# A change to a kernel

A Trainium2 kernel in raw Bass. Each change is traced through the code before it is run; then its result is given, and at the end why.

## The inputs

From the reference program:

~~~python
D_MODEL = 1024
BATCH = 1
SEQ = 512
DEPTH = 1
DEC_BATCH = 1
DEC_SEQ = 32
PAST_LEN = 1024
CHUNK = 64
Q_BLOCK = 128
EPS = 1e-6
GLA_HEADS = 4
GLA_DK = D_MODEL // 2 // GLA_HEADS
GLA_DV = D_MODEL // GLA_HEADS
GLA_RANK = 16
GLA_TAU = 16.0
GLA_CHUNK = 64
DIFF_HEADS = 8
DIFF_DH = D_MODEL // DIFF_HEADS // 2
DIFF_DV = 2 * DIFF_DH
N_GROUPS = 4
EXPERTS_PER_GROUP = 4
N_EXPERTS = N_GROUPS * EXPERTS_PER_GROUP
TOP_K = 2
D_EXPERT = 512
EXPERT_BLOCK = 128
GLA_QK = GLA_HEADS * GLA_DK
GLA_V = GLA_HEADS * GLA_DV
DIFF_QK = DIFF_HEADS * 2 * DIFF_DH
DIFF_V = DIFF_HEADS * DIFF_DV
IN_SIZES = (GLA_QK, GLA_QK, GLA_V, GLA_V, GLA_RANK, DIFF_QK, DIFF_QK, DIFF_V, D_MODEL, D_MODEL)
D_IN = sum(IN_SIZES)
kernel_name = "gla_diffattn_hmoe_streaming_step"
~~~

The reference program's inputs, by name, type and shape:

~~~text
x_prompt: float32 [1, 512, 1024]
x_sample: float32 [1, 32, 1024]
cache_k: float32 [1, 1, 1024, 8, 128]
cache_v: float32 [1, 1, 1024, 8, 128]
state_gla: float32 [1, 1, 4, 128, 256]
norm_mix: float32 [1, 1024]
w_in: float32 [1, 1024, 8208]
w_decay: float32 [1, 16, 512]
b_decay: float32 [1, 512]
gla_norm: float32 [1, 256]
w_proj_a: float32 [1, 1024, 1024]
lambda_q1: float32 [1, 64]
lambda_k1: float32 [1, 64]
lambda_q2: float32 [1, 64]
lambda_k2: float32 [1, 64]
diff_norm: float32 [1, 128]
w_proj_b: float32 [1, 1024, 1024]
w_out: float32 [1, 1024, 1024]
norm_ffn: float32 [1, 1024]
w_router_group: float32 [1, 1024, 4]
b_router_group: float32 [1, 4]
w_router_expert: float32 [1, 1024, 16]
b_router_expert: float32 [1, 16]
w_gate: float32 [1, 16, 1024, 512]
w_up: float32 [1, 16, 1024, 512]
w_down: float32 [1, 16, 512, 1024]
norm_final: float32 [1024]
~~~

## The kernel

This version passes the check below. Parts that the changes do not touch are left out, as marked.

~~~python
from contextlib import ExitStack
import concourse.bass as bass
from concourse import mybir
ALU = mybir.AluOpType
ACT = mybir.ActivationFunctionType
F32 = mybir.dt.float32
F16 = mybir.dt.float16
I32 = mybir.dt.int32
AX_X = mybir.AxisListType.X
P = 128
D = 1024
KC = D // P
TP = 512
TS = 32
NT = TP + TS
TILES = [(i * P, P) for i in range(TP // P)] + [(TP, TS)]
# ... lines 17 to 22 stand in the diff
RANK = 16
TAU = 16.0
NCH = TP // CHUNK + 1
DH, DVB = 8, 128
# ... lines 27 to 32 left out
MORE = (NT - 1) // CAP
# ... lines 34 to 55 stand in the diff
            elif kind in ("pa", "pb", "wo"):
                eng = "D"
# ... lines 58 to 63 left out
def build(nc, x_prompt, x_sample, cache_k, cache_v, state_gla, norm_mix, w_in, w_decay, b_decay, gla_norm, w_proj_a,
# ... lines 65 to 67 left out
    wtiles, wkinds, units = layout_of_units()
    bank_of = [u % 3 for u in range(len(units))]
# ... lines 70 to 76 stand in the diff
    ctx = ExitStack()
    with ctx:
        def sem(name):
            return ctx.enter_context(nc.semaphore(name))
        def sb(name, shape, dt=F32, stack=ctx):
            return stack.enter_context(nc.sbuf_tensor(name, shape, dt))
        ps = ctx.enter_context(nc.psum_tensor("ps", [P, 8, 512], F32))
# ... lines 84 to 89 left out
        g_mix, g_gla, g_diff, b_dec = small[:, 0:8], small[:, 8:16], small[:, 16:17], small[:, 17:21]
# ... lines 91 to 94 left out
        wr = sb("wr", [P, KC, NG + NE])
        br = sb("br", [P, NG + NE])
        w_code = sb("w_code", [P, KC, RANK])
# ... lines 98 to 147 stand in the diff
        sq2 = sb("sq2", [P, D], stack=merge)
        merge.close()
        dense.close()
# ... lines 151 to 160 left out
        x2 = sb("x2", [P, NTILE, D], stack=ex)
# ... lines 162 to 184 left out
        def rep(ap, axis, n):
            a = ap.unsqueeze(axis)
            shape = list(a.shape)
            shape[axis] = n
            return a.broadcast_to(shape)
# ... lines 190 to 195 left out
        def u_of(kind, nth, a, b):
            return next(u for u, d in enumerate(units) if (d["kind"], d["nth"], d["a"], d["b"]) == (kind, nth, a, b))
        s_x = [sem(f"s_x{i}") for i in range(NTILE)]
        s_small = sem("s_small")
        s_wcode = sem("s_wcode")
# ... lines 201 to 206 left out
        s_h = sem("s_h")
# ... lines 208 to 213 stand in the diff
        s_dec_mm, s_dec_rd = sem("s_dec_mm"), sem("s_dec_rd")
        s_abs, s_ln, s_delta, s_exps = sem("s_abs"), sem("s_ln"), sem("s_delta"), sem("s_exps")
        s_qk = sem("s_qk")
        s_ke_mm, s_ke = sem("s_ke_mm"), sem("s_ke")
# ... lines 218 to 224 left out
        s_dist = sem("s_dist")
# ... lines 226 to 229 left out
        s_pr, s_px, s_pT, s_pvq = sem("s_pr"), sem("s_px"), sem("s_pT"), sem("s_pvq")
# ... lines 231 to 237 stand in the diff
        s_x2 = [sem(f"s_x2_{i}") for i in range(NTILE)]
# ... lines 239 to 252 left out
        s_f, s_fsq, s_frs, s_fo, s_out = sem("s_f"), sem("s_fsq"), sem("s_frs"), sem("s_fo"), [sem("s_out0"), sem("s_out1")]
# ... lines 254 to 277 stand in the diff
        @block.sync
# ... lines 279 to 285 stand in the diff
            sp.wait_ge(s_unit, last_unit + 1)
            def load_expert(e, slot):
                e1 = bass.ds(e, 1)
                sp.dma_start(wg[:, slot], w_gate[0, e1].rearrange("a (c p) n -> p (a c) n", p=P)).then_inc(s_wg[slot], 16)
                sp.dma_start(wu[:, slot], w_up[0, e1].rearrange("a (c p) n -> p (a c) n", p=P)).then_inc(s_wu[slot], 16)
                return w_down[0, e1].rearrange("a (c p) n -> p (a c) n", p=P)
            for e in range(2):
                src = load_expert(e, e)
                sp.dma_start(wd[:, e], src).then_inc(s_wd[e], 16)
            with sp.Fori(0, NE // 2 - 1) as it:
                for k in range(2):
                    sp.wait_ge(s_gu, it * 2 + (k + 1))
                    src = load_expert(it * 2 + (k + 2), k)
# ... lines 299 to 302 left out
            for i in range(NOVF):
                e = sp.value_load(ovi[0:1, 1 + i:2 + i], min_val=0, max_val=NE - 1)
                with sp.If(n_ovf > i):
                    sp.wait_ge(s_gu, NE + i)
                    sp.wait_ge(s_dn, NE + i)
                    src = load_expert(e, 0)
                    sp.dma_start(wd[:, 0], src).then_inc(s_wd[0], 16)
            for i, (t0, n) in enumerate(TILES):
                sp.wait_ge(s_fo, i + 1)
                dst = y_prompt[0, t0:t0 + n] if i < NTILE - 1 else y_sample[0]
# ... lines 313 to 321 left out
        def _(pool):
            steps = [0]
            def step(ins):
                steps[0] += 1
                ins.then_inc(s_pool, 1)
                pool.wait_ge(s_pool, steps[0])
            step(pool.memset(ident[:], 0.0))
# ... lines 329 to 334 stand in the diff
                pool.dma_start(y_rows[CAP * (NE + i):CAP * (NE + i + 1)].rearrange("p (a n) -> p a n", n=256),
                               rep(att[:].rearrange("p h t -> p (h t)"), 1, D // 256)).then_inc(s_zero, 16)
            step(pool.memset(trif[:], 1.0))
            for a in range(2):
                t = trif[64 * a:64 * a + 64, :]
# ... lines 340 to 349 stand in the diff
            pool.wait_ge(s_S, NCH)
            pool.dma_start(new_s_s[0, 0].rearrange("h k v -> k h v"), S[:, 1]).then_inc(s_Sst, 16)
            pool.wait_ge(s_unit, last_pa + 1)
            emptied(pool, last_pa)
            pool.wait_ge(s_Sst, 32)
# ... lines 355 to 378 stand in the diff
                    pool.wait_ge(s_tt, 8 * (h - 1))
# ... lines 380 to 390 stand in the diff
            pool.wait_ge(s_vst, 32)
            for i, (t0, n) in enumerate(TILES):
                src = x_prompt[0, t0:t0 + n] if i < NTILE - 1 else x_sample[0]
                pool.dma_start(x2[0:n, i], src).then_inc(s_x2[i], 16)
            pool.dma_start(gffn[:], norm_ffn.broadcast_to([P, D])).then_inc(s_g, 16)
            pool.dma_start(gfin[:], norm_final.unsqueeze(0).broadcast_to([P, D])).then_inc(s_g, 16)
# ... lines 397 to 400 left out
            step(pool.affine_select(out=upper[:], in_=upper[:], compare_op=ALU.is_gt, fill=0.0, base=0,
                                    pattern=[[1, P]], channel_multiplier=-1))
# ... lines 403 to 434 left out
        def _(act):
            steps = [0]
            def step(ins):
                steps[0] += 1
                ins.then_inc(s_act, 1)
                act.wait_ge(s_act, steps[0])
            for i, (t0, n) in enumerate(TILES):
                src = x_prompt[0, t0:t0 + n] if i < NTILE - 1 else x_sample[0]
                act.dma_start(x0[0:n, i], src).then_inc(s_x[i], 16)
            with nc.allow_non_contiguous_dma("a few parameter columns"):
# ... lines 445 to 451 left out
                act.dma_start(w_code[:], w_in[0, :, C_CODE:C_CODE + RANK].rearrange("(c p) n -> p c n", p=P)).then_inc(s_wcode, 16)
                act.dma_start(w_dec[:], w_decay[0]).then_inc(s_wcode, 16)
                act.dma_start(wr[:, :, 0:NG], w_router_group[0].rearrange("(c p) n -> p c n", p=P)).then_inc(s_wcode, 16)
                act.dma_start(wr[:, :, NG:NG + NE], w_router_expert[0].rearrange("(c p) n -> p c n", p=P)).then_inc(s_wcode, 16)
                act.dma_start(br[:, 0:NG], b_router_group.broadcast_to([P, NG])).then_inc(s_wcode, 16)
                act.dma_start(br[:, NG:NG + NE], b_router_expert.broadcast_to([P, NE])).then_inc(s_wcode, 16)
            act.wait_ge(s_const, 1)
            for i, (t0, n) in enumerate(TILES):
# ... lines 460 to 467 stand in the diff
                    act.activation(code[:].rearrange("r (b t) -> r b t", b=2), ps[0:RANK, 4:6, 0:HALF], ACT.Copy).then_inc(s_code, 1)
                elif what == "dec":
# ... lines 470 to 498 left out
                elif what == "kout":
# ... lines 500 to 503 left out
                    for k in range(2):
                        act.activation(kb_rows[0:n, i % 2, 512 * k:512 * k + 512], ps[0:n, b + k], ACT.Copy).then_inc(s_krow, 1)
                elif what == "attn":
# ... lines 507 to 513 stand in the diff
                    n = TILES[i][1]
# ... lines 515 to 517 left out
                    act.activation(h2T[:, :, 0:n], ps[:, 3:5].rearrange("p b (c t) -> p (b c) t", t=P)[:, :, 0:n], ACT.Copy).then_inc(s_h2T, 1)
            def attention():
# ... lines 520 to 549 left out
                for g in range(2):
# ... lines 551 to 565 left out
                    for b in range(3):
# ... lines 567 to 569 left out
                        if b == 0 and g:
                            act.wait_ge(s_hpv, 4 * g)
                        act.activation(pTs_v[0:rows, 4 * b:4 * b + nb].rearrange("p c q -> p (c q)"),
                                       ps[0:rows, 6 + b % 2, 0:nb * P], ACT.Copy).then_inc(s_spT, 1)
                    head_norm(TS, 0)
            def probs_out(k):
                w = P * (k % 4 + 1)
                act.wait_ge(s_px, k + 1)
# ... lines 578 to 583 stand in the diff
                        act.wait_ge(s_Sst, 32)
# ... lines 585 to 606 stand in the diff
            act.activation(rt[:, 0, 0:NTILE * NG], rt[:, 0, 0:NTILE * NG], ACT.Exp).then_inc(s_ge, 1)
            act.wait_ge(s_ed, 1)
            act.activation(rs[:, 8], rs[:, 8], ACT.Exp).then_inc(s_ee, 1)
            def x_out(e, slot):
                act.wait_ge(s_xt, e + 1)
                act.activation(xgT[:, slot, 0:4].rearrange("p c t -> p (c t)"), ps[:, 4], ACT.Copy).then_inc(s_xtA, 1)
# ... lines 613 to 671 left out
        def _(pe):
# ... lines 673 to 677 left out
            for i, (t0, n) in enumerate(TILES):
                pe.wait_ge(s_h, i + 1)
                if i >= 2:
                    pe.wait_ge(s_hT, i - 1)
# ... lines 682 to 696 stand in the diff
                    if i >= 2:
# ... lines 698 to 703 left out
                elif what == "kend":
                    pe.wait_ge(s_qk, GH)
                    if i >= 4:
                        pe.wait_ge(s_ke, i - 3)
                    transposes(P, [(ps[0:n, 4 + i % 4, P * h:P * h + P], t2[:, h, t0:t0 + n]) for h in range(GH)], s_ke_mm)
                elif what == "gla":
# ... lines 710 to 716 stand in the diff
                    transposes(P, [(ps[0:n, b + h // 4, P * (h % 4):P * (h % 4) + P], kbT[:, h, t0:t0 + n]) for h in range(DH)], s_kx)
                elif what == "attn":
# ... lines 719 to 730 left out
            def gla_tile(i, t0, n):
# ... lines 732 to 738 stand in the diff
                for c in chunks:
                    p0, tc = CHUNK * (c % 2) if i < NTILE - 1 else 0, CHUNK * c
# ... lines 741 to 756 left out
                    for h in range(GH):
# ... lines 758 to 761 left out
                        last = pe.matmul(out, att[rows, h, 0:m], va[rows, i, DV * h:DV * h + DV], start=c == 0, stop=True)
                    last.then_inc(s_o, 1)
# ... lines 764 to 771 stand in the diff
                    w, b = P * (q + 1), 3 + 2 * (k % 2)
# ... lines 773 to 783 left out
                def values(k):
                    h, q = k // 4, k % 4
                    bank = 2 + 5 * (h % 2)
# ... lines 787 to 793 left out
                def out_t(h):
                    pe.wait_ge(s_bo, h + 1)
                    bank = 2 + 5 * (h % 2)
# ... lines 797 to 810 left out
                for g in range(2):
# ... lines 812 to 831 left out
                    for b in range(3):
# ... lines 833 to 838 left out
                        else:
                            transposes(P, [(ps[0:TS, 6, 0:P], scs[:, 0, PAST:PAST + TS])], s_spx)
# ... lines 841 to 850 stand in the diff
                    pe.wait_ge(s_bo, DH + g + 1)
                    transposes(TS, [(ps[:, 0, TS * j:TS * j + TS], ob[0:TS, P * j:P * j + P]) for j in range(4)], s_bx)
# ... lines 853 to 876 stand in the diff
            pe.wait_ge(s_A, 1)
            A = rt[:, 9].rearrange("p (i e) -> p i e", e=NE)
# ... lines 879 to 913 left out
            def count(e, slot):
# ... lines 915 to 949 left out
        def _(dve):
            steps = [0]
            def step(ins):
                steps[0] += 1
                ins.then_inc(s_dve, 1)
                dve.wait_ge(s_dve, steps[0])
            dve.memset(att[:], 0.0).then_inc(s_mz, 1)
            dve.wait_ge(s_small, 16 * 11)
            step(dve.tensor_tensor_reduce(lamt[:, 0], lamt[:, 0], lamt[:, 1], 1.0, 0.0, ALU.mult, ALU.add, lam[:, 0:1]))
            dve.tensor_tensor_reduce(lamt[:, 2], lamt[:, 2], lamt[:, 3], 1.0, 0.0, ALU.mult, ALU.add, lam[:, 1:2]).then_inc(s_lamp, 1)
            step(dve.tensor_scalar(g_diff_s, g_diff, 1.0 - LAM_INIT, None, ALU.mult))
            for i, (t0, n) in enumerate(TILES):
                dve.wait_ge(s_xsq, i + 1)
                step(dve.reciprocal(stat[0:n, 8 + i:9 + i], stat[0:n, 8 + i:9 + i]))
# ... lines 964 to 976 stand in the diff
                if what == "dec":
                    if i < GH:
                        dve.wait_ge(s_abs, i + 1)
                        src = ps[:, 4 + 2 * (i % 2):6 + 2 * (i % 2), 0:HALF]
                        dve.tensor_scalar(bT[:, i].rearrange("p (b t) -> p b t", b=2), src, b_dec[:, i:i + 1], 0.0, ALU.add, ALU.min).then_inc(s_dec_rd, 1)
                    if 1 <= i <= GH:
# ... lines 983 to 988 left out
                        step(dve.tensor_tensor(t2[:, f, 0:TP].rearrange("p (c t) -> p c t", t=CHUNK),
                                               rep(bv[:, :, CHUNK - 1], 2, CHUNK), bv, ALU.subtract))
                        dve.tensor_scalar(t2[:, f, TP:NT], bT[:, f, TP:NT], bT[:, f, NT - 1:NT], -1.0, ALU.subtract, ALU.mult).then_inc(s_delta, 1)
# ... lines 992 to 998 stand in the diff
                        step(dve.tensor_tensor(fmA[:, GH + f], fmA[:, GH + f], t3[:, f], ALU.mult))
                        dve.scalar_tensor_tensor(fmA[:, f], fmA[:, f], DK ** -0.5, t1[:, f], ALU.mult, ALU.mult).then_inc(s_qk, 1)
                elif what == "gla":
                    chunks = [2 * i, 2 * i + 1] if i < NTILE - 1 else [NCH - 1]
                    m = CHUNK if i < NTILE - 1 else TS
                    for c in chunks:
                        p0 = CHUNK * (c % 2) if i < NTILE - 1 else 0
# ... lines 1006 to 1019 left out
                        for h in range(GH):
# ... lines 1021 to 1023 left out
                            else:
                                last = dve.scalar_tensor_tensor(S[:, (c + 1) % 2, h], S_in[:, h] if c == NCH - 1 else S[:, c % 2, h],
                                                                ebl[:, h, c:c + 1], dS, ALU.mult, ALU.add)
                        last.then_inc(s_S, 1)
# ... lines 1028 to 1035 stand in the diff
                    last.then_inc(s_og, 1)
                    dve.wait_ge(s_ox, i + 1)
                    dve.tensor_tensor(fmA[:, :, t0:t0 + n], ps[:, 5:7].rearrange("p b (c t) -> p (b c) t", t=P)[:, :, 0:n],
                                      rep(g_gla, 2, n), ALU.mult).then_inc(s_oaT, 1)
# ... lines 1040 to 1055 left out
            def attention():
# ... lines 1057 to 1103 left out
                for g in range(2):
# ... lines 1105 to 1108 left out
                    for a in range(2):
                        dve.tensor_tensor_reduce(scs[:, a], ps[:, 3 * a:3 * a + 3].rearrange("p b n -> p (b n)")[:, 0:PAST + TS],
                                                 bias_s, 1.0, 3.0e38, ALU.add, ALU.min, att_st[:, g, a:a + 1]).then_inc(s_stt, 1)
# ... lines 1112 to 1115 left out
                    step(dve.tensor_scalar(scs[:, 1], scs[:, 1], st[:, 5:6], None, ALU.mult))
# ... lines 1117 to 1122 stand in the diff
                        dve.wait_ge(s_Sst, 32)
# ... lines 1124 to 1141 stand in the diff
                            emptied(dve, u_of("ga", d["nth"], a, b))
# ... lines 1143 to 1155 stand in the diff
                return rt[:, k, 0:NTILE * n].rearrange("p (i e) -> p i e", e=n)
# ... lines 1157 to 1159 left out
            dve.tensor_tensor(t3d(0, NG), gl, rep(rs[:, 0], 2, NG), ALU.subtract).then_inc(s_gd, 1)
# ... lines 1161 to 1284 left out
def kernel(**inputs):
# ... lines 1286 to 1291 left out
    for name in _INS:
        a = _np.ascontiguousarray(inputs[name])
        arrays[f"in_{name}_dram"] = a
        args.append(nc.dram_tensor(f"in_{name}_dram", a.shape, _mybir.dt.from_np(a.dtype), kind="ExternalInput").ap())
    for i, shape in enumerate(_OUTS):
        args.append(nc.dram_tensor(f"out_{i}_dram", shape, F32, kind="ExternalOutput").ap())
# ... lines 1298 to 1300 left out
~~~

## The check

Each version is built for the chip and then run in the instruction-level simulator with its race detector on. The run must end, and the outputs must be finite and agree with the reference within bounds. A version can fail by a data race, a semaphore race, a deadlock, NaN or inf, wrong values, a read of memory that it has not written, or a refusal by the build. The simulator fills memory that was never written with NaN and refuses most reads of bytes that still belong to an earlier tile. The race detector takes semaphore waits and drains, with what follows from them, as order. Queue order serves between TensorE's matmuls and transposes, except in the row-tile case below; on another engine it does not order a compute instruction's write after an earlier compute instruction's read, whatever the distance. It also counts as data races, when nothing orders them, two engines on one PSUM bank and 32-partition quadrant, reads included; two matmuls from different row tiles of one tiling mode into one bank and quadrant; and two Pool instructions in which different Q7 cores both read or both write the same 16 partitions, the cores being counted from each operand's start partition. A wait on an engine's compute instruction covers its earlier compute instructions. Most reads of SBUF or PSUM bytes last written under another tensor's name are refused, padding included.

## Change 1, to the kernel above

~~~diff
--- before.py
+++ after.py
@@ -17,6 +17,7 @@
 NTILE = len(TILES)
 HALF = NT // 2
 PAST = 1024
+VBUF = 3
 EPS = 1e-6
 CHUNK = 64
 GH, DK, DV = 4, 128, 256
@@ -34,22 +35,27 @@
 NOVF = 2 * NT // CAP
 NBLK = NE + NOVF
 BIG = 1e30
-WC = 512
-RING = 3
+WC = 256
+RING = 2
+SPLIT = ("qa", "ka", "va", "ra", "ga", "qb", "kb", "vb", "gb")
+F32R = mybir.dt.float32r
 C_QA, C_KA, C_VA, C_RA, C_CODE = 0, 512, 1024, 2048, 3072
 C_QB, C_KB, C_VB, C_GA, C_GB = 3088, 4112, 5136, 6160, 7184
 def layout_of_units():
-    tiles = [("w_in", C_QA), ("w_in", C_KA), ("w_in", C_VA), ("w_in", C_VA + WC), ("w_in", C_RA), ("w_in", C_RA + WC),
-             ("w_in", C_GA), ("w_in", C_GA + WC), ("w_proj_a", 0), ("w_proj_a", WC)]
-    tiles += [("w_in", c + n * WC) for c in (C_QB, C_KB, C_VB) for n in range(2)]
-    tiles += [("w_in", C_GB), ("w_proj_b", 0), ("w_in", C_GB + WC), ("w_proj_b", WC), ("w_out", 0), ("w_out", WC)]
-    kinds = ["qa", "ka", "va", "va", "ra", "ra", "ga", "ga", "pa", "pa", "qb", "qb", "kb", "kb", "vb", "vb",
-             "gb", "pb", "gb", "pb", "wo", "wo"]
-    nth = [0, 0, 0, 1, 0, 1, 0, 1, 0, 1, 0, 1, 0, 1, 0, 1, 0, 0, 1, 1, 0, 1]
+    stages = [("qa", "w_in", C_QA, GH * DK), ("ka", "w_in", C_KA, GH * DK), ("va", "w_in", C_VA, GH * DV),
+              ("ra", "w_in", C_RA, GH * DV), ("ga", "w_in", C_GA, D), ("pa", "w_proj_a", 0, D),
+              ("qb", "w_in", C_QB, D), ("kb", "w_in", C_KB, D), ("vb", "w_in", C_VB, D), ("gb", "w_in", C_GB, D),
+              ("pb", "w_proj_b", 0, D), ("wo", "w_out", 0, D)]
+    tiles, kinds, nth = [], [], []
+    for kind, name, col, width in stages:
+        for n in range(width // WC):
+            tiles.append((name, col + n * WC))
+            kinds.append(kind)
+            nth.append(n)
     units, emptied = [], {"A": 0, "D": 0}
     for n, kind in enumerate(kinds):
         token_major = kind in ("va", "ra", "vb", "wo")
-        parts = [(i, 0) for i in range(NTILE)] if token_major else [(f, h) for f in range(4) for h in range(2)]
+        parts = [(i, 0) for i in range(0, NTILE, 2)] if token_major else [(f, h) for f in range(WC // P) for h in range(2)]
         for m, (a, b) in enumerate(parts):
             if kind in ("ra", "ga", "gb"):
                 eng = "A"
@@ -70,7 +76,11 @@
     stage_units = {}
     for u, d in enumerate(units):
         stage_units.setdefault(d["tile"], []).append(u)
-    tiles_of = {k: [n for n, kk in enumerate(wkinds) if kk == k] for k in set(wkinds)}
+    units_of = {}
+    for u, d in enumerate(units):
+        units_of.setdefault(d["kind"], []).append(u)
+    split_at = {n: k for k, n in enumerate(n for n, kind in enumerate(wkinds) if kind in SPLIT)}
+    split_tiles = list(split_at)
     h2_rows = nc.dram_tensor("h2_rows", (NT, D), F32)
     y_rows = nc.dram_tensor("y_rows", (NBLK * CAP, D), F32)
     h2_rows, y_rows = h2_rows.ap(), y_rows.ap()
@@ -98,50 +108,62 @@
         w_dec = sb("w_dec", [RANK, GH * DK])
         dense = ExitStack()
         ring = sb("ring", [P, RING, KC * WC], stack=dense)
-        hT = sb("hT", [P, KC, NT], stack=dense)
+        w_hi = sb("w_hi", [P, 2, KC * WC], F32R, stack=dense)
+        w_lo = sb("w_lo", [P, 2, KC * WC], F32R, stack=dense)
+        decay = ExitStack()
+        bT = sb("bT", [P, GH, NT], stack=decay)
+        t2 = sb("t2", [P, GH, NT], stack=decay)
+        t1 = sb("t1", [P, GH, NT], stack=decay)
+        t3 = sb("t3", [P, GH, NT], stack=decay)
+        decay.close()
         mixT = sb("mixT", [P, KC, NT], stack=dense)
+        low = ExitStack()
+        S = sb("S", [P, 2, GH, DV], stack=low)
+        S_in = sb("S_in", [P, GH, DV], stack=low)
+        kend = sb("kend", [P, NTILE, GH, DK], stack=low)
+        att = sb("att", [P, GH, CHUNK], stack=low)
+        ebl = sb("ebl", [P, GH, NCH], stack=low)
+        keep = sb("keep", [P, NT], stack=low)
+        code = sb("code", [RANK, NT], stack=low)
+        sqa = sb("sqa", [P, DV], stack=low)
+        low.close()
+        qbT = sb("qbT", [P, DH, NT], stack=dense)
+        obT = qbT
+        sgb = sb("sgb", [P, KC, NT], stack=dense)
+        ht = ExitStack()
+        h_hi = sb("h_hi", [P, KC, NT], F32R, stack=ht)
+        h_lo = sb("h_lo", [P, KC, NT], F32R, stack=ht)
         gla = ExitStack()
-        fmA = sb("fmA", [P, 8, NT], stack=gla)
-        code = sb("code", [RANK, NT], stack=gla)
-        va = sb("va", [P, NTILE, GH * DV], stack=gla)
-        ra = sb("ra", [P, NTILE, GH * DV], stack=gla)
-        kend = sb("kend", [P, NTILE, GH, DK], stack=gla)
-        S = sb("S", [P, 2, GH, DV], stack=gla)
-        att = sb("att", [P, GH, CHUNK], stack=gla)
-        ebl = sb("ebl", [P, GH, NCH], stack=gla)
         xa = ExitStack()
         x0 = sb("x0", [P, NTILE, D], stack=xa)
         sq0 = sb("sq0", [P, D], stack=xa)
         xa.close()
-        bT = sb("bT", [P, GH, NT], stack=gla)
-        t1 = sb("t1", [P, GH, NT], stack=gla)
-        t2 = sb("t2", [P, GH, NT], stack=gla)
-        t3 = sb("t3", [P, GH, NT], stack=gla)
-        keep = sb("keep", [P, NT], stack=gla)
-        sqa = sb("sqa", [P, DV], stack=gla)
-        S_in = sb("S_in", [P, GH, DV], stack=gla)
+        va = sb("va", [P, NTILE, GH * DV], stack=gla)
+        ra = sb("ra", [P, NTILE, GH * DV], stack=gla)
+        fmA = sb("fmA", [P, 8, NT], stack=gla)
+        wc_hi = sb("wc_hi", [P, KC, P], F32R, stack=gla)
+        wc_lo = sb("wc_lo", [P, KC, P], F32R, stack=gla)
         gla.close()
         dif = ExitStack()
-        qbT = sb("qbT", [P, DH, NT], stack=dif)
         kbT = sb("kbT", [P, DH, NT], stack=dif)
         vb = sb("vb", [P, NTILE, DH * DVB], stack=dif)
         kb_rows = sb("kb_rows", [P, 2, D], stack=dif)
         dist = sb("dist", [P, TP], stack=dif)
-        dist_s = sb("dist_s", [P, PAST + TS], stack=dif)
         bias = sb("bias", [P, 2, TP + TS // 2], stack=dif)
         slope = sb("slope", [P, 2], stack=dif)
-        kraw = sb("kraw", [P, 2, PAST // P, P], stack=dif)
-        kcT = sb("kcT", [P, 2, PAST], stack=dif)
-        vc = sb("vc", [P, 4, PAST // P, P], stack=dif)
         sc = sb("sc", [P, 2, 2, TP + 16], stack=dif)
         pT = sb("pT", [P, 2, TP], stack=dif)
         att_st = sb("att_st", [P, 2, 8], stack=dif)
         ob = sb("ob", [P, TP], stack=dif)
         dif.close()
+        ht.close()
+        smp = ExitStack()
+        kraw = sb("kraw", [P, 2, PAST // P, P], stack=smp)
+        kcT = sb("kcT", [P, 2, PAST], stack=smp)
+        vc = sb("vc", [P, VBUF, PAST // P, P], stack=smp)
+        dist_s = sb("dist_s", [P, PAST + TS], stack=smp)
+        smp.close()
         merge = ExitStack()
-        sb("qbT_kept", [P, DH, NT], stack=merge)
-        obT = qbT
-        sgb = sb("sgb", [P, 4, NT], stack=merge)
         tmpm = sb("tmpm", [P, 2, HALF], stack=merge)
         h2 = sb("h2", [P, 2, D], stack=merge)
         h2T = sb("h2T", [P, KC, P], stack=merge)
@@ -208,6 +230,8 @@
         s_hx = sem("s_hx")
         s_hT = sem("s_hT")
         s_w = [sem(f"s_w{i}") for i in range(RING)]
+        s_hi, s_lo = sem("s_hi"), sem("s_lo")
+        s_wc_hi, s_wc = sem("s_wc_hi"), sem("s_wc")
         s_unit = sem("s_unit")
         s_ev = {"A": sem("s_evA"), "D": sem("s_evD")}
         s_code_mm, s_code = sem("s_code_mm"), sem("s_code")
@@ -231,7 +255,7 @@
         s_sqr = sem("s_sqr")
         s_bsq, s_brs, s_bo, s_bx, s_obT = sem("s_bsq"), sem("s_brs"), sem("s_bo"), sem("s_bx"), sem("s_obT")
         s_kc = [sem("s_kc0"), sem("s_kc1")]
-        s_vc = [sem(f"s_vc{i}") for i in range(4)]
+        s_vc = [sem(f"s_vc{i}") for i in range(VBUF)]
         s_kcx, s_kcT = sem("s_kcx"), sem("s_kcT")
         s_ssc, s_stt, s_sexp, s_spr = sem("s_ssc"), sem("s_stt"), sem("s_sexp"), sem("s_spr")
         s_spx, s_spT, s_hpv = sem("s_spx"), sem("s_spT"), sem("s_hpv")
@@ -254,24 +278,28 @@
         hooks = {}
         def hook(u, *what):
             hooks.setdefault(u, []).append(what)
-        hook(stage_units[1][-1], "code")
-        va_units = stage_units[2] + stage_units[3]
+        hook(units_of["ka"][-1], "code")
         for f in range(GH + 2):
-            hook(va_units[min(2 * f, len(va_units) - 1)], "dec", f)
+            hook(units_of["va"][2 * f], "dec", f)
         for i in range(NTILE):
-            hook(stage_units[5][i], "kend", i)
-        ga_units = stage_units[6] + stage_units[7]
+            hook(units_of["ra"][6 + i], "kend", i)
+            hook(units_of["ga"][3 * i + 2], "gla", i)
+            hook(units_of["vb"][2 * i + 1], "kout", i)
+        hook(units_of["gb"][-1], "attn")
+        last_wo = [units_of["wo"][-len(TILES[::2]) + i // 2] for i in range(NTILE)]
         for i in range(NTILE):
-            hook(ga_units[3 * i + 2], "gla", i)
-        vb_units = stage_units[14] + stage_units[15]
-        for i in range(NTILE):
-            hook(vb_units[2 * i + 1], "kout", i)
-        hook(vb_units[-1], "attn")
-        for i in range(NTILE):
-            hook(stage_units[21][i], "h2", i)
-            hook(stage_units[21][min(i + 1, NTILE - 1)], "router", i)
-        first_qb, first_gb, last_unit = stage_units[10][0], stage_units[16][0], len(units) - 1
-        last_pa = stage_units[9][-1]
+            hook(last_wo[i], "h2", i)
+            hook(last_wo[min(i + 1, NTILE - 1)], "router", i)
+        first_qb, last_unit = units_of["qb"][0], len(units) - 1
+        last_pa = units_of["pa"][-1]
+        def tile_ring(n):
+            return ring[:, n % RING]
+        def rows_of(dst, d, bank):
+            a, cols = d["a"], slice(WC * d["nth"], WC * d["nth"] + WC)
+            if a < NTILE - 1:
+                return dst[:, a:a + 2, cols], ps[:, bank].rearrange("p (i n) -> p i n", n=WC)
+            p0 = P - TS if d["tile"] in split_at else 0
+            return dst[0:TS, a, cols], ps[p0:p0 + TS, bank, 0:WC]
         def emptied(eng, u):
             eng.wait_ge(s_ev[units[u]["eng"]], units[u]["count"])
         block = ctx.enter_context(nc.Block())
@@ -279,7 +307,9 @@
         def _(sp):
             dram = {"w_in": w_in, "w_proj_a": w_proj_a, "w_proj_b": w_proj_b, "w_out": w_out}
             for n, (name, col) in enumerate(wtiles):
-                if n >= RING:
+                if n - RING in split_at:
+                    sp.wait_ge(s_lo, split_at[n - RING] + 1)
+                elif n >= RING:
                     sp.wait_ge(s_unit, stage_units[n - RING][-1] + 1)
                 src = dram[name][0, :, col:col + WC].rearrange("(c p) n -> p c n", p=P)
                 sp.dma_start(ring[:, n % RING, :].rearrange("p (c n) -> p c n", c=KC), src).then_inc(s_w[n % RING], 16)
@@ -329,6 +359,8 @@
             step(pool.affine_select(out=ident[:], in_=ident[:], compare_op=ALU.not_equal, fill=1.0, base=0,
                                     pattern=[[-1, P]], channel_multiplier=1))
             step(pool.memset(ones[:], 1.0))
+            step(pool.memset(wc_hi[:].bitcast(F32), 0.0))
+            step(pool.memset(wc_lo[:].bitcast(F32), 0.0))
             step(pool.memset(eps[:], EPS))
             pool.wait_ge(s_mz, 1)
             for i in range(NOVF):
@@ -340,10 +372,10 @@
                 step(pool.affine_select(out=t, in_=t, compare_op=ALU.is_ge, fill=0.0, base=0,
                                         pattern=[[1, CHUNK]], channel_multiplier=-1))
             pool.tensor_copy(trimask[:], trif[:]).then_inc(s_const, 1)
-            pool.wait_ge(s_hT, NTILE)
             step(pool.memset(keep[:], 1.0))
             step(pool.memset(keep[:, 0:TP].rearrange("p (c t) -> p c t", t=CHUNK)[:, :, 0:1], 0.0))
             pool.memset(keep[:, TP:TP + 1], 0.0).then_inc(s_const, 1)
+            pool.wait_ge(s_ke_mm, NTILE)
             pool.dma_start(S_in[:], state_gla[0, 0].rearrange("h k v -> k h v")).then_inc(s_sin, 16)
             pool.wait_ge(s_S, NCH - 1)
             pool.dma_start(new_s_p[0, 0].rearrange("h k v -> k h v"), S[:, 0]).then_inc(s_Sst, 16)
@@ -355,24 +387,29 @@
             step(pool.iota(dist[:], pattern=[[-1, TP]], base=TP - P, channel_multiplier=1,
                            allow_small_or_imprecise_dtypes=True))
             for j in range(4):
-                step(pool.iota(dist_s[32 * j:32 * j + 32], pattern=[[-1, PAST + TS]], base=PAST,
-                               channel_multiplier=1, allow_small_or_imprecise_dtypes=True))
                 for g in range(2):
                     step(pool.memset(slope[32 * j:32 * j + 32, g:g + 1], 2.0 ** -(4 * g + j + 1)))
-            pool.memset(att_st[:], 0.0).then_inc(s_dist, 1)
-            def load_cache(h):
-                pool.dma_start(kraw[:, h % 2], cache_k[0, 0, :, h, :].rearrange("(c p) d -> p c d", p=P)).then_inc(s_kc[h % 2], 16)
-                pool.dma_start(vc[:, h % 4], cache_v[0, 0, :, h, :].rearrange("(c p) d -> p c d", p=P)).then_inc(s_vc[h % 4], 16)
-            for h in range(2):
-                load_cache(h)
+            step(pool.memset(att_st[:], 0.0))
             for i, (t0, n) in enumerate(TILES):
                 pool.wait_ge(s_krow, 2 * (i + 1))
                 dst = new_k_p[0, 0, t0:t0 + n] if i < NTILE - 1 else new_k_s[0, 0]
                 pool.dma_start(dst.rearrange("t h d -> t (h d)"), kb_rows[0:n, i % 2]).then_inc(s_kst[i % 2], 16)
-            emptied(pool, vb_units[-1])
-            emptied(pool, vb_units[-2])
+            emptied(pool, units_of["vb"][-1])
+            emptied(pool, units_of["vb"][-2])
             pool.dma_start(new_v_p[0, 0].rearrange("(i p) h d -> p i (h d)", p=P), vb[:, 0:4]).then_inc(s_vst, 16)
             pool.dma_start(new_v_s[0, 0].rearrange("t h d -> t (h d)"), vb[0:TS, 4]).then_inc(s_vst, 16)
+            pool.wait_ge(s_unit, units_of["gb"][-1] + 1)
+            for j in range(4):
+                last = pool.iota(dist_s[32 * j:32 * j + 32], pattern=[[-1, PAST + TS]], base=PAST,
+                                 channel_multiplier=1, allow_small_or_imprecise_dtypes=True)
+            last.then_inc(s_dist, 1)
+            def load_cache(h):
+                pool.dma_start(kraw[:, h % 2], cache_k[0, 0, :, h, :].rearrange("(c p) d -> p c d", p=P)).then_inc(s_kc[h % 2], 16)
+                if h >= VBUF:
+                    pool.wait_ge(s_hpv, h - VBUF + 1)
+                pool.dma_start(vc[:, h % VBUF], cache_v[0, 0, :, h, :].rearrange("(c p) d -> p c d", p=P)).then_inc(s_vc[h % VBUF], 16)
+            for h in range(2):
+                load_cache(h)
             pool.wait_ge(s_bs, 1)
             for h in range(DH):
                 if h >= 2:
@@ -380,11 +417,7 @@
                 pool.tensor_scalar(bias[:, h % 2, 0:TP], dist[:], 2.0 ** -(h + 1), None, ALU.mult).then_inc(s_bias, 1)
             for h in range(2, DH):
                 pool.wait_ge(s_kcx, 2 * (h - 1))
-                pool.dma_start(kraw[:, h % 2], cache_k[0, 0, :, h, :].rearrange("(c p) d -> p c d", p=P)).then_inc(s_kc[h % 2], 16)
-                if h >= 4:
-                    pool.wait_ge(s_hpv, h - 3)
-                pool.dma_start(vc[:, h % 4], cache_v[0, 0, :, h, :].rearrange("(c p) d -> p c d", p=P)).then_inc(s_vc[h % 4], 16)
-            pool.wait_ge(s_unit, first_gb + 1)
+                load_cache(h)
             pool.wait_ge(s_obT, DH + 2)
             for i in range(2):
                 pool.wait_ge(s_kst[i], 16 * ((NTILE + 1 - i) // 2))
@@ -460,8 +493,16 @@
                 act.wait_ge(s_x[i], 16)
                 step(act.activation(sq0[0:n], x0[0:n, i], ACT.Square, accum_out=stat[0:n, i:i + 1]))
                 act.activation(stat[0:n, 8 + i:9 + i], stat[0:n, i:i + 1], ACT.Sqrt, bias=eps[0:n], scale=1.0 / D).then_inc(s_xsq, 1)
+            act.wait_ge(s_wcode, 96)
+            act.activation(wc_hi[:, :, 0:RANK], w_code[:], ACT.Copy).then_inc(s_wc_hi, 1)
             act.wait_ge(s_lamp, 1)
             act.activation(lam[:, 2:4], lam[:, 0:2], ACT.Exp).then_inc(s_lame, 1)
+            def take_apart(n):
+                k = split_at[n]
+                act.wait_ge(s_w[n % RING], 16 * (n // RING + 1))
+                if k >= 2:
+                    act.wait_ge(s_unit, stage_units[split_tiles[k - 2]][-1] + 1)
+                act.activation(w_hi[:, k % 2], tile_ring(n), ACT.Copy).then_inc(s_hi, 1)
             def do(what, i=0):
                 if what == "code":
                     act.wait_ge(s_code_mm, 1)
@@ -507,7 +548,7 @@
                     attention()
                 elif what == "h2":
                     n = TILES[i][1]
-                    emptied(act, stage_units[21][i])
+                    emptied(act, last_wo[i])
                     step(act.activation(sq2[0:n], x2[0:n, i], ACT.Square, accum_out=stat[0:n, 40 + i:41 + i]))
                     act.activation(stat[0:n, 45 + i:46 + i], stat[0:n, 40 + i:41 + i], ACT.Sqrt, bias=eps[0:n], scale=1.0 / D).then_inc(s_2sq, 1)
                 elif what == "router":
@@ -578,6 +619,8 @@
                 if k >= 2:
                     act.wait_ge(s_pvq, k - 1)
                 act.activation(pT[:, k % 2, 0:w], ps[:, k % 2, 0:w], ACT.Copy).then_inc(s_pT, 1)
+            take_apart(0)
+            take_apart(1)
             for u, d in enumerate(units):
                 if d["eng"] == "A":
                     if u == first_qb or (u == first_qb + 1):
@@ -585,22 +628,21 @@
                     act.wait_ge(s_unit, u + 1)
                     kind, a, b, bank = d["kind"], d["a"], d["b"], bank_of[u]
                     if d["token_major"]:
-                        t0, n = TILES[a]
-                        dst = {"va": va, "ra": ra, "vb": vb}[kind][0:n, a, WC * d["nth"]:WC * d["nth"] + WC]
-                        act.activation(dst, ps[0:n, bank], ACT.Silu if kind == "ra" else ACT.Copy).then_inc(s_ev["A"], 1)
+                        dst, src = rows_of({"va": va, "ra": ra, "vb": vb}[kind], d, bank)
+                        act.activation(dst, src, ACT.Silu if kind == "ra" else ACT.Copy).then_inc(s_ev["A"], 1)
                     else:
-                        f = 4 * d["nth"] + a
+                        f = WC // P * d["nth"] + a
                         cols = slice(HALF * b, HALF * b + HALF)
-                        dst = {"qa": fmA[:, f, cols], "ka": fmA[:, GH + a, cols], "ga": mixT[:, f, cols], "qb": qbT[:, f, cols],
-                               "kb": kbT[:, f, cols], "gb": sgb[:, a, cols]}[kind]
-                        if kind == "gb" and d["nth"] == 1:
-                            act.wait_ge(s_ev["D"], units[u_of("pb", 0, a, b)]["count"])
+                        dst = {"qa": fmA[:, f % 8, cols], "ka": fmA[:, (GH + f) % 8, cols], "ga": mixT[:, f, cols], "qb": qbT[:, f, cols],
+                               "kb": kbT[:, f, cols], "gb": sgb[:, f, cols]}[kind]
                         if kind in ("ga", "gb"):
                             act.activation(dst, ps[:, bank, 0:HALF], ACT.Sigmoid).then_inc(s_ev["A"], 1)
                         elif kind == "qb":
                             act.activation(dst, ps[:, bank, 0:HALF], ACT.Copy, scale=-DQ ** -0.5).then_inc(s_ev["A"], 1)
                         else:
                             act.activation(dst, ps[:, bank, 0:HALF], ACT.Copy).then_inc(s_ev["A"], 1)
+                if d["last"] and d["tile"] + RING in split_at:
+                    take_apart(d["tile"] + RING)
                 for what in hooks.get(u, []):
                     do(*what)
             act.wait_ge(s_gd, 1)
@@ -682,15 +724,20 @@
                 b = 4 + 2 * (i % 2)
                 transposes(n, [(ps[:, b + c // 4, P * (c % 4):P * (c % 4) + n], x0[0:n, i, P * c:P * c + P]) for c in range(KC)], s_hx)
             pe.wait_ge(s_hT, NTILE)
+            def three_products(out, left, right, first, final):
+                pe.matmul(out, left[0], right[0], start=first, stop=False)
+                pe.matmul(out, left[0], right[1], start=False, stop=False)
+                return pe.matmul(out, left[1], right[0], start=False, stop=final)
             def do(what, i=0):
                 n = TILES[i][1] if i < NTILE else 0
                 t0 = TILES[i][0] if i < NTILE else 0
                 if what == "code":
-                    pe.wait_ge(s_wcode, 96)
+                    pe.wait_ge(s_wc, 1)
                     for b in range(2):
+                        cols = slice(HALF * b, HALF * b + HALF)
                         for c in range(KC):
-                            last = pe.matmul(ps[0:RANK, 4 + b, 0:HALF], w_code[:, c], hT[:, c, HALF * b:HALF * b + HALF],
-                                             start=c == 0, stop=c == KC - 1)
+                            last = three_products(ps[:, 4 + b, 0:HALF], (wc_hi[:, c], wc_lo[:, c]),
+                                                  (h_hi[:, c, cols], h_lo[:, c, cols]), c == 0, c == KC - 1)
                     last.then_inc(s_code_mm, 1)
                 elif what == "dec" and i < GH:
                     pe.wait_ge(s_code, 1)
@@ -710,7 +757,7 @@
                     gla_tile(i, t0, n)
                 elif what == "kout":
                     b = 3 + 2 * (i % 2)
-                    for u in stage_units[13][-2:]:
+                    for u in units_of["kb"][-2:]:
                         emptied(pe, u)
                     if i >= 2:
                         pe.wait_ge(s_krow, 2 * (i - 1))
@@ -732,7 +779,7 @@
                 chunks = [2 * i, 2 * i + 1] if i < NTILE - 1 else [NCH - 1]
                 m = CHUNK if i < NTILE - 1 else TS
                 pe.wait_ge(s_ke, NTILE)
-                for u in stage_units[3][-2:] + stage_units[2][-2:]:
+                for u in units_of["va"][-2:]:
                     emptied(pe, u)
                 if i:
                     pe.wait_ge(s_oaT, i)
@@ -764,8 +811,9 @@
                 pe.wait_ge(s_og, i + 1)
                 transposes(n, [(ps[:, 5 + c // 4, P * (c % 4):P * (c % 4) + n], ra[0:n, i, P * c:P * c + P]) for c in range(8)], s_ox)
             def attention():
-                for u in stage_units[11][-2:] + stage_units[15][-2:] + stage_units[14][-2:]:
+                for u in units_of["qb"][-2:] + units_of["vb"][-2:]:
                     emptied(pe, u)
+                emptied(pe, units_of["gb"][-1])
                 pe.wait_ge(s_krow, 2 * NTILE)
                 def scores(k):
                     h, q = k // 4, k % 4
@@ -841,10 +889,10 @@
                     pe.wait_ge(s_spT, 3 * g + 3)
                     for j in range(4):
                         h = 4 * g + j
-                        pe.wait_ge(s_vc[h % 4], 16 * (h // 4 + 1))
+                        pe.wait_ge(s_vc[h % VBUF], 16 * (h // VBUF + 1))
                         for c in range(PAST // P + 1):
                             kk = P if c < PAST // P else TS
-                            rhs = vc[:, h % 4, c] if c < PAST // P else vb[0:TS, 4, DVB * h:DVB * h + DVB]
+                            rhs = vc[:, h % VBUF, c] if c < PAST // P else vb[0:TS, 4, DVB * h:DVB * h + DVB]
                             last = pe.matmul(ps[0:TS, 0, DVB * j:DVB * j + DVB], pTs_v[0:kk, c, 32 * j:32 * j + 32], rhs,
                                              start=c == 0, stop=c == PAST // P)
                         last.then_inc(s_hpv, 1)
@@ -853,24 +901,42 @@
             for u, d in enumerate(units):
                 n, kind, a, b, bank = d["tile"], d["kind"], d["a"], d["b"], bank_of[u]
                 if d["first"]:
-                    pe.wait_ge(s_w[n % RING], 16 * (n // RING + 1))
+                    if n in split_at:
+                        pe.wait_ge(s_lo, split_at[n] + 1)
+                    else:
+                        pe.wait_ge(s_w[n % RING], 16 * (n // RING + 1))
                     if kind == "pa":
                         pe.wait_ge(s_oaT, NTILE)
-                    if kind == "gb":
+                    if kind == "pb":
                         pe.wait_ge(s_obT, DH + 2)
                     if kind == "wo" and d["nth"] == 0:
-                        emptied(pe, stage_units[19][-1])
+                        emptied(pe, units_of["pb"][-1])
                 if u >= 3:
                     emptied(pe, u - 3)
-                w = ring[:, n % RING, :].rearrange("p (c n) -> p c n", c=KC)
-                act_in = {"pa": fmA, "pb": obT, "wo": mixT}.get(kind, hT)
-                for c in range(KC):
-                    if d["token_major"]:
-                        t0, m = TILES[a]
-                        last = pe.matmul(ps[0:m, bank], act_in[:, c, t0:t0 + m], w[:, c], start=c == 0, stop=c == KC - 1)
-                    else:
-                        last = pe.matmul(ps[:, bank, 0:HALF], w[:, c, P * a:P * a + P], act_in[:, c, HALF * b:HALF * b + HALF],
-                                         start=c == 0, stop=c == KC - 1)
+                if n in split_at:
+                    w = [part[:, split_at[n] % 2].rearrange("p (c n) -> p c n", c=KC) for part in (w_hi, w_lo)]
+                else:
+                    w = tile_ring(n).rearrange("p (c n) -> p c n", c=KC)
+                    act_in = {"pa": fmA, "pb": obT, "wo": mixT}[kind]
+                if d["token_major"]:
+                    for k, (t0, m) in enumerate(TILES[a:a + 2]):
+                        if n in split_at:
+                            t0, m = t0 + m - P, P
+                        out = ps[0:m, bank, WC * k:WC * k + WC]
+                        for c in range(KC):
+                            if n in split_at:
+                                last = three_products(out, (h_hi[:, c, t0:t0 + m], h_lo[:, c, t0:t0 + m]), (w[0][:, c], w[1][:, c]),
+                                                      c == 0, c == KC - 1)
+                            else:
+                                last = pe.matmul(out, act_in[:, c, t0:t0 + m], w[:, c], start=c == 0, stop=c == KC - 1)
+                else:
+                    feats, cols = slice(P * a, P * a + P), slice(HALF * b, HALF * b + HALF)
+                    for c in range(KC):
+                        if n in split_at:
+                            last = three_products(ps[:, bank, 0:HALF], (w[0][:, c, feats], w[1][:, c, feats]),
+                                                  (h_hi[:, c, cols], h_lo[:, c, cols]), c == 0, c == KC - 1)
+                        else:
+                            last = pe.matmul(ps[:, bank, 0:HALF], w[:, c, feats], act_in[:, c, cols], start=c == 0, stop=c == KC - 1)
                 last.then_inc(s_unit, 1)
                 for what in hooks.get(u, []):
                     do(*what)
@@ -964,13 +1030,23 @@
                 dve.tensor_scalar(x0[0:n, i], x0[0:n, i], stat[0:n, 8 + i:9 + i], None, ALU.mult).then_inc(s_h, 1)
                 dve.wait_ge(s_hx, i + 1)
                 b = 4 + 2 * (i % 2)
-                dve.tensor_tensor(hT[:, :, t0:t0 + n], ps[:, b:b + 2].rearrange("p b (c t) -> p (b c) t", t=P)[:, :, 0:n],
-                                  rep(g_mix, 2, n), ALU.mult).then_inc(s_hT, 1)
+                src = ps[:, b:b + 2].rearrange("p b (c t) -> p (b c) t", t=P)[:, :, 0:n]
+                step(dve.tensor_tensor(h_hi[:, :, t0:t0 + n], src, rep(g_mix, 2, n), ALU.mult))
+                for c in range(KC):
+                    last = dve.scalar_tensor_tensor(h_lo[:, c, t0:t0 + n], src[:, c], g_mix[:, c:c + 1],
+                                                    h_hi[:, c, t0:t0 + n].bitcast(F32), ALU.mult, ALU.subtract)
+                last.then_inc(s_hT, 1)
             dve.wait_ge(s_lame, 1)
             step(dve.tensor_tensor(lam[:, 4:5], lam[:, 3:4], lam[:, 2:3], ALU.subtract))
             step(dve.tensor_scalar(lam[:, 4:5], lam[:, 4:5], LAM_INIT, None, ALU.subtract))
+            dve.wait_ge(s_wc_hi, 1)
+            dve.tensor_tensor(wc_lo[:, :, 0:RANK], w_code[:], wc_hi[:, :, 0:RANK].bitcast(F32), ALU.subtract).then_inc(s_wc, 1)
             dve.wait_ge(s_hT, NTILE)
             dve.wait_ge(s_const, 2)
+            def take_apart(n):
+                k = split_at[n]
+                dve.wait_ge(s_hi, k + 1)
+                dve.tensor_tensor(w_lo[:, k % 2], tile_ring(n), w_hi[:, k % 2].bitcast(F32), ALU.subtract).then_inc(s_lo, 1)
             def do(what, i=0):
                 n = TILES[i][1] if i < NTILE else 0
                 t0 = TILES[i][0] if i < NTILE else 0
@@ -992,7 +1068,7 @@
                     if i >= 2:
                         f = i - 2
                         if f == 0:
-                            for u in stage_units[1][-2:]:
+                            for u in units_of["ka"][-2:] + units_of["qa"][-2:]:
                                 emptied(dve, u)
                         dve.wait_ge(s_exps, f + 1)
                         step(dve.tensor_tensor(t2[:, f], t2[:, f], fmA[:, GH + f], ALU.mult))
@@ -1028,8 +1104,7 @@
                     dve.wait_ge(s_osq, i + 1)
                     step(dve.reciprocal(stat[0:n, 32:36], stat[0:n, 20:24]))
                     if i == 0:
-                        for k in (4, 5):
-                            emptied(dve, stage_units[k][-1])
+                        emptied(dve, units_of["ra"][-1])
                     for h in range(GH):
                         last = dve.scalar_tensor_tensor(ra[0:n, i, DV * h:DV * h + DV], ps[0:n, 5 + h // 2, DV * (h % 2):DV * (h % 2) + DV],
                                                         stat[0:n, 32 + h:33 + h], ra[0:n, i, DV * h:DV * h + DV], ALU.mult, ALU.mult)
@@ -1117,6 +1192,8 @@
                     dve.scalar_tensor_tensor(scs[:, 0], scs[:, 0], st[:, 4:5], scs[:, 1], ALU.mult, ALU.add).then_inc(s_spr, 1)
                     head_norm(TS, DH + g, 0)
                     head_out(DH + g, 0, qbT[:, 4 * g:4 * g + 4, TP:NT], ps[:, 0, 0:4 * TS].rearrange("p (j t) -> p j t", j=4))
+            take_apart(0)
+            take_apart(1)
             for u, d in enumerate(units):
                 if d["eng"] == "D":
                     if u == first_qb or (u == first_qb + 1):
@@ -1124,18 +1201,16 @@
                     dve.wait_ge(s_unit, u + 1)
                     kind, a, b, bank = d["kind"], d["a"], d["b"], bank_of[u]
                     if kind == "wo":
-                        t0, n = TILES[a]
                         if d["nth"] == 0:
-                            dve.wait_ge(s_x2[a], 16)
-                        col = WC * d["nth"]
-                        last = dve.tensor_tensor(x2[0:n, a, col:col + WC], ps[0:n, bank], x2[0:n, a, col:col + WC], ALU.add)
-                        last.then_inc(s_ev["D"], 1)
+                            for k in range(a, min(a + 2, NTILE)):
+                                dve.wait_ge(s_x2[k], 16)
+                        dst, src = rows_of(x2, d, bank)
+                        dve.tensor_tensor(dst, src, dst, ALU.add).then_inc(s_ev["D"], 1)
                     elif d["token_major"]:
-                        t0, n = TILES[a]
-                        dst = {"va": va, "ra": ra, "vb": vb}[kind][0:n, a, WC * d["nth"]:WC * d["nth"] + WC]
-                        dve.tensor_copy(dst, ps[0:n, bank]).then_inc(s_ev["D"], 1)
+                        dst, src = rows_of({"va": va, "ra": ra, "vb": vb}[kind], d, bank)
+                        dve.tensor_copy(dst, src).then_inc(s_ev["D"], 1)
                     else:
-                        f = 4 * d["nth"] + a
+                        f = WC // P * d["nth"] + a
                         cols = slice(HALF * b, HALF * b + HALF)
                         src = ps[:, bank, 0:HALF]
                         if kind == "pa":
@@ -1143,13 +1218,15 @@
                             dve.tensor_tensor(mixT[:, f, cols], src, mixT[:, f, cols], ALU.mult).then_inc(s_ev["D"], 1)
                         elif kind == "pb":
                             emptied(dve, u_of("gb", d["nth"], a, b))
-                            step(dve.tensor_tensor(tmpm[:, b], src, sgb[:, a, cols], ALU.mult))
+                            step(dve.tensor_tensor(tmpm[:, b], src, sgb[:, f, cols], ALU.mult))
                             dve.tensor_tensor(mixT[:, f, cols], mixT[:, f, cols], tmpm[:, b], ALU.add).then_inc(s_ev["D"], 1)
                         elif kind == "qb":
                             dve.tensor_scalar(qbT[:, f, cols], src, -DQ ** -0.5, None, ALU.mult).then_inc(s_ev["D"], 1)
                         else:
-                            dst = {"qa": fmA[:, f, cols], "ka": fmA[:, GH + a, cols], "kb": kbT[:, f, cols]}[kind]
+                            dst = {"qa": fmA[:, f % 8, cols], "ka": fmA[:, (GH + f) % 8, cols], "kb": kbT[:, f, cols]}[kind]
                             dve.tensor_copy(dst, src).then_inc(s_ev["D"], 1)
+                if d["last"] and d["tile"] + RING in split_at:
+                    take_apart(d["tile"] + RING)
                 for what in hooks.get(u, []):
                     do(*what)
             def t3d(k, n):
~~~

### Trace

1. Hunks in order.
- Constants: VBUF=3, WC 512→256, RING 3→2, SPLIT kinds, F32R. The layout is rebuilt from stages; token-major units now take two tiles each.
- `units_of`, `split_at` and `split_tiles` replace `tiles_of`.
- SBUF is re-laid: w_hi/w_lo, h_hi/h_lo, wc_hi/wc_lo are new. decay, low, ht and smp become separate stacks. qbT and sgb move into dense, and qbT_kept goes.
- Semaphores s_hi, s_lo, s_wc_hi, s_wc are added; s_w and s_vc each lose one.
- Hooks are re-indexed and attention moves to the last gb unit. SP waits s_lo.
- Pool: wc memsets are added, the s_hT wait goes, an s_ke_mm wait comes before S_in, dist_s and the caches load after gb, and the first_gb wait goes.
- ACT and DVE: `take_apart`, `rows_of`. PE: `three_products`, padded code and last tile, the s_obT wait moved to pb.

2. Does it fit? From ring: ring 2·8·256·4=16384, w_hi 16384, w_lo 16384, mixT 17408, qbT 17408, sgb 17408, h_hi+h_lo 34816, giving 136192. The dif stack: 17408+20480+8192+2048+4224+8+8448+4096+64+2048=67016. gla is 20480+20480+17408+8192=66560. The peak is 203208. The old peak was 49152+17408+17408+122256=206224. The new one is smaller, so space closes.

3. Offsets after w_lo, for aliasing: bT 0–8704, t2 –17408, t1 –26112, t3 –34816. mixT lies on bT and t2. S is 17408–25600, S_in –29696, kend –39936, then att, ebl, keep, code, sqa. qbT is 17408–34816 and sgb 34816–52224. smp totals 8192+8192+12288+4224=32896, inside h_hi+h_lo.

4. Can ACT's ga sigmoid hit bT or t2 while still read? The kend hooks stand at ra[6..10] of 12 units. PE there does `pe.wait_ge(s_qk, GH)`, so every decay step on DVE is finished, and PE itself reads t2. ACT's ga write waits `s_unit, u + 1`, signalled by a later PE instruction. TensorE order plus that semaphore covers both.

5. Can the S_in DMA land on t1/t3 too early? `pool.wait_ge(s_ke_mm, NTILE)` follows PE's s_qk wait, so t1 and t3 are consumed. S writes by DVE follow PE products that waited `s_ke, NTILE`, later than s_qk. These are ordered.

6. qbT over S, S_in and kend: the units first_qb and first_qb+1 keep the `s_Sst, 32` wait; it follows s_S = NCH, and so the last read of kend and DVE's last read of S_in, while PE's read of S_in is covered by the `s_unit, u + 1` wait. Which engine takes which qb unit is chosen in left-out lines, so alternation is unseen. sgb over the tail of kend, att, ebl, keep, code and sqa: gb evacuation waits s_unit, after PE waited s_oaT for the pa units. This closes.

7. keep's memset without the s_hT wait: keep formerly lay in the gla stack with x0. Now it lies past t3 and kend's end, so no earlier owner exists. The preceding `tensor_copy(trimask...)` is unstepped, but both operands start at partition 0, so the same Q7 cores serve the same partitions.

8. The weight pipeline. Trip n=0: ACT waits s_w[0]≥16, writes w_hi[0], s_hi=1; DVE waits 1, writes w_lo[0], s_lo=1; PE waits 1. SP's n=2 waits s_lo≥1, after both ring reads. Trip n=2, k=2: ACT waits s_w[0]≥32 and the last s_unit of tile 0 before rewriting w_hi[0]. DVE's rewrite of w_lo[0] inherits that through s_hi. Middle: pa tiles 16–19 are unsplit; n=20 has k=16, SP waits tile 18's s_unit, and ACT waits the last unit of split tile 14. Last split tile: no take_apart is called for the pb tiles that follow gb.

9. Could `take_apart` deadlock? ACT blocks after evacuating unit u, waiting for units ≤ u. PE's unit u waits `emptied(pe, u - 3)` and, in a split tile, its s_lo, signalled earlier; a pa tile waits s_w and s_oaT instead of s_lo, signalled earlier too. DVE evacuates u before waiting s_hi. Hooks come after in all three programs. No cycle.

10. Token-major units. For a=0 and 2, `ps[:, bank]` becomes [128,2,256], matching dst. For a=4 in split tiles, t0=512+32−128=416, so rows 96–127 hold tokens 512–543; rows_of reads ps[96:128] into dst[0:32]. wo uses p0=0 with m=32. Two groups share a bank, and the second `start` clears the written bits: the first group is already complete, and the PSUM page of the Trainium skill says only bits are cleared, not data. Values stand.

11. The split arithmetic: h_lo = src·g − h_hi, w_lo = ring − w_hi; three products omit only lo·lo. scalar_tensor_tensor has one PSUM tensor, which is legal. wc_hi/wc_lo columns beyond 16 are memset before s_const 1; ACT waits s_const, DVE waits s_wc_hi, PE waits s_wc. No unwritten bytes are read. Whether the builder objects to zeros written through a bitcast for F32R operands is not stated by the Trainium skill.

12. Units and attention share banks 0–2. PE waits `emptied(pe, units_of["gb"][-1])`; all gb units are ACT's, so the three latest banks are empty. Afterwards pb waits `s_obT, DH + 2`.

13. smp over h_hi/h_lo: Pool waits the last gb s_unit, PE's final h read. The iotas start at 0, 32, 64, 96 on disjoint partitions, so no two write the same 16. The later bias tensor_scalar uses other cores there, after the s_bs wait; its increment is in left-out lines, though DVE's bias_s work would need s_dist.

14. Cache with three buffers: h=3 issues kraw after s_kcx≥4, then waits s_hpv≥1. Group 0's scores need kraw(3), already issued; head 0's pv raises s_hpv to 1; vc(3) loads slot 0 and PE waits 16·(3//3+1)=32. h=6 waits s_hpv≥4, end of group 0; h=7 issues kraw, then waits 5. No cycle.

15. Tail. last_wo indices are −3,−3,−2,−2,−1, giving the order h2 0, router 0, h2 1, router 1, h2 2 and so on, as before. merge now ends at 101376+18560=119936, below the old 128640. x2's offset is in left-out lines; smp and dif readers are finished at s_obT = 10, and s_kst/s_vst waits remain.

16. Weighing: no fault stands in the printed lines. The riskiest new access is mixT over bT/t2, closed by PE's `s_qk, GH` wait ahead of ga's s_unit. The remaining doubt is F32R operand rules and the hidden ex layout. The forecast is that it passes.

Verdict before the run: it passes the check (chance of passing: 77 in 100).

### Result

The version passed the check.

## Why change 1 passed

A near version deadlocked:

~~~text
DeadlockException: Deadlock detected!
simulate(): machine quiescent with 15 timeline(s) still parked — deadlock:
  Core 0: PE waits for PL, PL waits for PE.
  The program has branches, so an instruction said to be still to come may never run.
  Core 0: PE is stuck at I-6322 (EventSemaphore, just before kernel.py:717): s_kc1 (Sem172) is 16 and must be >= 32. PL I-491 (DMACopy, kernel.py:407) would add 16, but PL is stuck at it; 2 more inst
~~~

From that version to this one:

~~~diff
--- before.py
+++ after.py
@@ -406,4 +406,6 @@
             def load_cache(h):
                 pool.dma_start(kraw[:, h % 2], cache_k[0, 0, :, h, :].rearrange("(c p) d -> p c d", p=P)).then_inc(s_kc[h % 2], 16)
+                if h >= VBUF:
+                    pool.wait_ge(s_hpv, h - VBUF + 1)
                 pool.dma_start(vc[:, h % VBUF], cache_v[0, 0, :, h, :].rearrange("(c p) d -> p c d", p=P)).then_inc(s_vc[h % VBUF], 16)
             for h in range(2):
@@ -416,6 +418,4 @@
             for h in range(2, DH):
                 pool.wait_ge(s_kcx, 2 * (h - 1))
-                if h >= VBUF:
-                    pool.wait_ge(s_hpv, h - VBUF + 1)
                 load_cache(h)
             pool.wait_ge(s_obT, DH + 2)
~~~

The tightest place is the cache reload with three value slots. `load_cache(h)` issues the `kraw` DMA first and only then runs `pool.wait_ge(s_hpv, h - VBUF + 1)`, which guards just `vc[:, h % VBUF]`.

For h=3 the keys of head 3 need only `s_kcx` ≥ 4. PE can therefore finish group 0's scores, and head 0's value product raises `s_hpv` to 1. That frees slot 0, and PE waits `s_vc[0]` ≥ 32 before head 3's product. Heads 4 and 5 wait 2 and 3, and head 6 waits 4, all inside group 0. Head 7 waits 5, which head 4's product gives.

The near version ran the `s_hpv` wait before `load_cache(h)`, so it held back `kraw` too. Its message shows `s_kc1` at 16 with 32 required: head 1's load had arrived and head 3's had not. PL was stuck at the DMACopy that would add 16: line 407 is the `kraw` load, and the second load into slot 1 is head 3's, which stood behind the wait for `s_hpv` ≥ 1. PE could not give that before group 0's scores. The rule comes from the code and the message: a wait for a consumer's progress must not precede a load that the consumer needs first.

The trace in hindsight. Step 14 decided it: it placed `kraw` ahead of the `s_hpv` wait, followed h=3 to 32 on `s_vc[0]`, and gave 4 and 5 for heads 6 and 7; these recount correctly. The sums 203208, 206224 and 119936 also recount. Step 16 ranked `mixT` over `bT`/`t2` as the riskiest access, whereas the near version broke in the cache loads, which step 14 had already closed. Step 13 rested on left-out lines for the `s_bs` order, step 6 for the engine of each qb unit, and step 15 for x2's offset. The pass settles, for the checker, step 11's doubt about F32R zeros through a bitcast and those hidden orders; it settles nothing about the chip.

To carry over. When a change cuts the buffer count of one of two loads issued together on a queue, check that the new slot-reuse wait stands after any load the consumer needs in order to raise that semaphore, starting with the first head that reuses a slot.
